# A change to a kernel

A Trainium2 kernel in Tile. Each change is traced through the code before it is run; then its result is given, and at the end why.

## The inputs

From the reference program:

~~~python
D_MODEL = 1024
BATCH = 1
SEQ = 1024
DEPTH = 1
EPS = 1e-6
D_FF = 2816
MLA_HEADS = 8
MLA_Q_RANK = 384
MLA_KV_RANK = 256
MLA_NOPE = 64
MLA_ROPE = 32
MLA_V = 64
MLA_THETA = 10000.0
MLA_WIDTH = MLA_HEADS * MLA_V
DIL_HEADS = 8
DIL_HEAD_DIM = 64
DIL_PATTERNS = ((128, 1), (512, 4), (2048, 16))
DIL_WIDTH = DIL_HEADS * DIL_HEAD_DIM
ROPE_THETA = 500000.0
ROPE_DIM = DIL_HEAD_DIM // 4
N_BRANCH = 2
Q_BLOCK = 128
NEG = -1e30
IN_SPLITS = (MLA_Q_RANK, MLA_KV_RANK, MLA_ROPE, DIL_WIDTH, DIL_WIDTH, DIL_WIDTH, N_BRANCH * D_MODEL)
IN_DIM = int(sum(IN_SPLITS))
kernel_name = 'hybrid_mla_dilated_macaron_block'
_drawn_inputs = setup_inputs
def setup_inputs(seed: int = 0) -> dict:
    key = jax.random.key(seed)
    ks = iter(jax.random.split(key, 32))
    def w(shape, fan_in):
        return jax.random.normal(next(ks), (DEPTH,) + shape, jnp.float32) * (fan_in ** -0.5)
    def gain(n):
        return 1.0 + 0.05 * jax.random.normal(next(ks), (DEPTH, n), jnp.float32)
    x = jax.random.normal(next(ks), (BATCH, SEQ, D_MODEL), jnp.float32)
    offset = jax.random.randint(next(ks), (BATCH, 1), 0, 4096, dtype=jnp.int32)
    positions = (offset + jnp.arange(SEQ, dtype=jnp.int32)[None, :]).astype(jnp.int32)
    return {
        'x': x,
        'positions': positions,
        'ffn1_pre_g': gain(D_MODEL),
        'ffn1_post_g': gain(D_MODEL),
        'ffn1_w_gate': w((D_MODEL, D_FF), D_MODEL),
        'ffn1_w_up': w((D_MODEL, D_FF), D_MODEL),
        'ffn1_w_down': w((D_FF, D_MODEL), D_FF),
        'mix_pre_g': gain(D_MODEL),
        'w_in': w((D_MODEL, IN_DIM), D_MODEL),
        'b_gate': 0.1 * jax.random.normal(next(ks), (DEPTH, N_BRANCH * D_MODEL), jnp.float32),
        'q_norm_g': gain(MLA_Q_RANK),
        'w_uq': w((MLA_Q_RANK, MLA_HEADS * (MLA_NOPE + MLA_ROPE)), MLA_Q_RANK),
        'kv_norm_g': gain(MLA_KV_RANK),
        'w_uk': w((MLA_KV_RANK, MLA_HEADS * MLA_NOPE), MLA_KV_RANK),
        'w_uv': w((MLA_KV_RANK, MLA_HEADS * MLA_V), MLA_KV_RANK),
        'w_branch_a': w((MLA_WIDTH, D_MODEL), MLA_WIDTH),
        'w_branch_b': w((DIL_WIDTH, D_MODEL), DIL_WIDTH),
        'w_out': w((D_MODEL, D_MODEL), D_MODEL),
        'mix_post_g': gain(D_MODEL),
        'ffn2_pre_g': gain(D_MODEL),
        'ffn2_post_g': gain(D_MODEL),
        'ffn2_w_gate': w((D_MODEL, D_FF), D_MODEL),
        'ffn2_w_up': w((D_MODEL, D_FF), D_MODEL),
        'ffn2_w_down': w((D_FF, D_MODEL), D_FF),
    }
def setup_inputs(seed=0):
    import zlib
    import numpy as np
    out = dict(_drawn_inputs(seed))
    spreads = {}
    factors = {'q_norm_g': 2.949, 'ffn2_post_g': 3.734}
    for name, (base, spread) in spreads.items():
        noise = np.random.default_rng([zlib.crc32(name.encode()), seed]).standard_normal(out[name].shape)
        drawn = base * np.exp(spread * noise) if base else spread * noise
        out[name] = __import__('jax').numpy.asarray(drawn.astype(out[name].dtype))
    for name, factor in factors.items():
        out[name] = (out[name] * factor).astype(out[name].dtype)
    return out
~~~

## The kernel

This version passes the check below. Parts that the changes do not touch are left out, as marked.

~~~python
import heapq
import math
import numpy as np
import concourse.bass as bass
import concourse.tile as tile
from concourse import mybir
F32 = mybir.dt.float32
F32R = mybir.dt.float32r
I32 = mybir.dt.int32
AF = mybir.ActivationFunctionType
ALU = mybir.AluOpType
AX = mybir.AxisListType
S = 1024
D = 1024
DFF = 2816
P = 128
NT = S // P
NK = D // P
# ... lines 19 to 30 left out
    for _ in range(n - 1):
# ... lines 32 to 44 left out
        for _ in range(n):
# ... lines 46 to 59 left out
def _constants():
# ... lines 61 to 76 left out
    c[:, C_SEL + P : C_MJ] = sel.T
    c[:, C_MJ : C_MJ + 4] = p // 32 == np.arange(4)[None, :]
    c[:, C_MJ + 4 : C_INV] = p % 4 == np.arange(4)[None, :]
    for o, theta, half in ((0, 10000.0, 16), (16, 500000.0, 8)):
        e = np.arange(half, dtype=np.float32) / np.float32(half)
        c[:, C_INV + o : C_INV + o + half] = np.float32(1.0) / np.power(np.float32(theta), e)
# ... lines 83 to 89 stand in the diff
class Tokens:
    def __init__(self, n):
        self.free, self.waiting = n, []
class Plan:
    LAG = 0.2
# ... lines 95 to 101 left out
    def spawn(self, gen, rank=5):
        self.alive.add(gen)
        self._at(self.now, lambda: self._step(gen, rank))
    def set(self, ev):
        ev.left -= 1
        if ev.left == 0:
            for fn in ev.waiting:
                self._at(self.now, fn)
            ev.waiting = []
    def release(self, tok, n=1):
        tok.free += n
        while tok.free > 0 and tok.waiting:
            tok.free -= 1
            self._at(self.now, heapq.heappop(tok.waiting)[2])
    def _step(self, gen, rank):
        while True:
# ... lines 118 to 123 left out
            if isinstance(w, Event):
                if w.left <= 0:
                    continue
                w.waiting.append(go)
# ... lines 128 to 144 left out
        _, _, (_, dur, write), go = heapq.heappop(q)
# ... lines 146 to 160 left out
def _build(tc, es, a, consts, out, dbg):
    nc = tc.nc
    sb = es.enter_context(tc.tile_pool(name="sb", bufs=1))
    pp = es.enter_context(tc.tile_pool(name="pp", bufs=1, space=bass.MemoryType.PSUM))
    dr = es.enter_context(tc.tile_pool(name="dr", bufs=1, space=bass.MemoryType.DRAM))
    V, A, G, T = nc.vector, nc.scalar, nc.gpsimd, nc.tensor
    load = nc.sync.dma_start
    plan = Plan()
    spawn = plan.spawn
# ... lines 170 to 174 left out
    def slot(shape, dt=F32, name="u"):
        return sb.tile(shape, dt, tag="u", bufs=NU, name=nm(name))
    def half_slot(shape, dt=F32, name="t"):
        return sb.tile(shape, dt, tag="t", bufs=4, name=nm(name))
    def small(shape, dt=F32, name="m", bufs=4):
        return sb.tile(shape, dt, tag=f"m_{name}", bufs=bufs, name=nm(name))
    def two_banks():
        return pp.tile([P, 2, 512], F32, tag="s", bufs=2, name=nm("s"))
    def bank():
        return pp.tile([P, 512], F32, tag="b", bufs=4, name=nm("b"))
    def keep(shape, dt=F32, name="c"):
        return sb.tile(shape, dt, tag=name, name=name)
    S2 = Tokens(2)
    B1 = Tokens(4)
    def pe(cols, fn):
        return ("pe", cols / 2400.0, fn)
    def act(n, fn):
        return ("act", 0.1 + n * 0.00085, fn)
    def dve(n, fn):
        return ("dve", 0.07 + n * 0.00105, fn)
    def dve2(n, fn):
        return ("dve", 0.07 + n * 0.00058, fn)
    def pool(n, fn):
        return ("pool", 0.15 + n * 0.0021, fn)
    def dma(kb, fn):
        return ("dma", kb / 350.0, fn)
    def mm(o, terms):
        n = len(terms)
        for i, (l, r) in enumerate(terms):
            T.matmul(o, l, r, start=(i == 0), stop=(i == n - 1))
    def three(ah, al, bh, bl):
        return [(ah, bh), (ah, bl), (al, bh)]
    cst = keep([P, C_END - C_MJ + P], F32, "cst")
    ident = cst[:, 0:P]
# ... lines 209 to 212 left out
        def write():
            v = small([P, 1], name="var")
            G.tensor_scalar(v, ssq, 1.0 / n, EPS, op0=ALU.mult, op1=ALU.add)
            r = small([P, 1], name="rstd")
            G.tensor_tensor(r, v, neg_half, op=ALU.pow)
            box.append(r)
# ... lines 219 to 232 left out
    def transpose_split(src, hi, lo, n=4, rows=P):
        yield B1
        box = []
        def tr():
            b = bank()
            for i in range(n):
                T.transpose(b[:rows, i * P : (i + 1) * P], src(i), ident)
            box.append(b[:rows, : n * P].rearrange("p (n c) -> p n c", c=P))
        yield pe(n * 256, tr)
        yield act(n * P, lambda: A.copy(hi, box[0]))
        yield dve(n * P, lambda: V.tensor_sub(lo, box[0], hi))
        plan.release(B1)
    def prenorm(src, g, X, t, rank, xn=None):
        bx, rs = [], []
# ... lines 247 to 255 left out
        hf, j = divmod(t, 4)
        xh, xl = X.half(hf)
        done = Event(2)
# ... lines 259 to 269 left out
    def store(dst, src, kb):
        yield dma(kb, lambda: load(dst, src))
    def postnorm(y, g, res_src, dst, t, box, junk, pool_cols, parts=1):
        bx, rs = [], []
# ... lines 274 to 282 left out
            def write():
                eng.tensor_mul(xn[:, cols], y[:, cols], g()[:, cols])
# ... lines 285 to 309 left out
    def split(src, hi, lo, n):
        yield act(n, lambda: A.copy(hi, src))
        yield pool(n, lambda: G.tensor_sub(lo, src, hi))
    class Box:
        pass
    def run_now(fn):
        fn()
        return
        yield
    NB = DFF // 256
    def ffn(X, wg, wu, wd, post, first, started=None):
# ... lines 321 to 327 left out
        def prep_gu():
            yield 2.0
            for b in range(NB):
# ... lines 331 to 344 left out
                for c in range(2):
                    for m in range(2):
# ... lines 347 to 351 left out
                        for kh in range(2):
                            ks = slice(4 * kh, 4 * kh + 4)
# ... lines 354 to 356 left out
        def prep_d():
            for b in range(NB):
                for c in range(2):
# ... lines 360 to 365 left out
                    def ld():
# ... lines 367 to 375 left out
        def epi(b, c, hf, bs):
            ps = bs.ps
            hb, ev = hid[b, c]
            cs = slice(512 * hf, 512 * hf + 512)
# ... lines 380 to 384 left out
            def mul():
                V.tensor_mul(bx.sg, ps[:, 1, :], bx.sg)
# ... lines 387 to 391 left out
        def gu():
            for b in range(NB):
# ... lines 394 to 398 left out
                for c, hf in order:
# ... lines 400 to 407 left out
                    for m in range(2):
                        wb, ev = ws[b, c, m]
                        yield ev
                        def write():
                            if m == 0:
                                bs.ps = two_banks()
                            wh, wl = wb.w
                            terms = []
                            for k in range(NK):
                                terms += three(wh[:, k, :], wl[:, k, :], X.h[hf][:, k, :], X.l[hf][:, k, :])
                            mm(bs.ps[:, m, :], terms)
# ... lines 419 to 422 left out
        def evac(b, t, n, ps, ev):
            ns = slice(512 * n, 512 * n + 512)
            if b == 0:
                if acc[t] is None:
                    acc[t] = slot([P, D], name="acc")
                yield act(512, lambda: A.copy(acc[t][:, ns], ps))
            else:
                yield dve(512, lambda: V.tensor_add(acc[t][:, ns], acc[t][:, ns], ps))
            plan.release(B1)
            plan.set(ev)
# ... lines 433 to 435 left out
        def down():
            yield first
            for b in range(NB):
                for c in range(2):
                    yield wds[b, c][1]
                for t in range(NT):
# ... lines 442 to 447 left out
                    ts = slice(t * P, (t + 1) * P)
                    for n in range(2):
                        ns = slice(512 * n, 512 * n + 512)
                        yield B1
                        bs = Box()
                        def write():
                            bs.ps = bank()
                            terms = []
                            for c in range(2):
                                hb, wb = hid[b, c][0], wds[b, c][0]
                                terms += three(hb.h[:, ts], hb.l[:, ts], wb.h[:, ns], wb.l[:, ns])
                            mm(bs.ps, terms)
                        yield pe(6 * 512, write)
                        spawn(evac(b, t, n, bs.ps, ev), 1)
# ... lines 462 to 465 left out
            plan.set(last_done)
        spawn(prep_gu(), 8)
        spawn(prep_d(), 8)
        spawn(gu(), 8)
        spawn(down(), 5)
# ... lines 471 to 480 stand in the diff
    oa_d = dr.tile([512, S], F32, name="oa_d")
    ob_d = dr.tile([512, S], F32, name="ob_d")
    w_in = a["w_in"]
    X1, Xm, X2 = XT(), XT(), XT()
    gb = {}
    def gain(key, src, n, factor=None):
        def fetch():
            t = slot([P, n], name=key)
            load(t, src[0:1, :].broadcast_to([P, n]))
            gb[key] = t
        yield dma(512, fetch)
        if factor is not None:
            yield dve2(n, lambda: V.tensor_scalar(gb[key], gb[key], factor, None, op0=ALU.mult))
    def begin():
        def one(t):
            bx = []
            def ld():
                xt = slot([P, D], name="x")
                load(xt, a["x"][t * P : (t + 1) * P, :])
                bx.append(xt)
            yield dma(512, ld)
# ... lines 502 to 519 left out
        bx = []
# ... lines 521 to 527 left out
    ct = keep(shp, F32, "ct")
    st = keep(shp, F32, "st")
    nst = keep(shp, F32, "nst")
    rot_ready = Event()
    def tables():
# ... lines 533 to 538 left out
        bx = Box()
# ... lines 540 to 565 left out
        for dst, shift in ((st, 0.0), (ct, math.pi / 2)):
# ... lines 567 to 574 left out
        plan.set(rot_ready)
    spawn(tables(), 4)
    ffn1_done = ffn(X1, a["ffn1_w_gate"], a["ffn1_w_up"], a["ffn1_w_down"], post1, rot_ready, tail1)
    def rope(x, t, o, f):
        hh = x.shape[1]
        cs = ct[:, t, o : o + f]
        sn, ns = st[:, t, o : o + f], nst[:, t, o : o + f]
        bc = [P, hh, f]
        def write():
            u = small([P, hh, 2, f], name="ru", bufs=2)
            w = small([P, hh, 2, f], name="rw", bufs=2)
            G.tensor_tensor(u, x, cs[:, None, None, :].broadcast_to([P, hh, 2, f]), op=ALU.mult)
            G.tensor_tensor(w[:, :, 0, :], x[:, :, 1, :], ns[:, None, :].broadcast_to(bc), op=ALU.mult)
            G.tensor_tensor(w[:, :, 1, :], x[:, :, 0, :], sn[:, None, :].broadcast_to(bc), op=ALU.mult)
            G.tensor_tensor(x, u, w, op=ALU.add)
        yield ("pool", 0.6 + hh * f * 6 * 0.0021, write)
    proj_tok = Tokens(2)
    proj_raw = Tokens(2)
    dil_ready = Event(6)
    gate_ready = [Event(4) for _ in range(8)]
    turns = [Event() for _ in range(15)]
    xm_free = [Event(), Event()]
# ... lines 597 to 612 stand in the diff
            else:
# ... lines 614 to 653 stand in the diff
            yield B1
            hf, j = divmod(t, 4)
            js = slice(j * P, (j + 1) * P)
            bs = Box()
            def write():
                bs.ps = bank()
                terms = []
                for k in range(NK):
                    wh, wl = bx.w[k // 4]
                    terms += three(Xm.h[hf][:, k, js], Xm.l[hf][:, k, js], wh[:, k % 4, :], wl[:, k % 4, :])
                mm(bs.ps[:, :256], terms)
            yield pe(24 * 256, write)
            spawn(evac(t, bs.ps), 4)
        plan.release(proj_tok, 2)
# ... lines 668 to 692 stand in the diff
                wh, wl = bx.w[c]
                if part == 0:
                    bs.ps = bank()
                n = 0
                k = part
                for l, r in three(wh[:, k, :], wl[:, k, :], Xm.h[hf][:, k, :], Xm.l[hf][:, k, :]):
                    T.matmul(bs.ps, l, r, start=(part == 0 and n == 0), stop=(part == 7 and n == 2))
# ... lines 700 to 720 stand in the diff
    def fillers():
# ... lines 722 to 740 stand in the diff
        def lg():
            load(gq[:, 0:384], a["q_norm_g"][0:1, :].broadcast_to([P, 384]))
            load(gq[:, 384:640], a["kv_norm_g"][0:1, :].broadcast_to([P, 256]))
        yield dma(50, lg)
        cn_tok = Tokens(4)
        def compress(c0, n, wn, wide, chunks, c_first):
            ws = []
            k0 = 0
            while k0 < NK:
                m = min(wn, NK - k0)
                bx = []
                yield dma(400, lambda: bx.append(raw_tile(w_in, 128 * k0, m, c0, wide)))
                hl = (slot([P, m, wide], F32R, "wch"), slot([P, m, wide], F32R, "wcl"))
                yield from split(bx[0], *hl, m * wide)
                ws.append(hl)
                k0 += m
            for _ in range(chunks):
                cth.append(slot([P, S], F32R, "cth"))
                ctl.append(slot([P, S], F32R, "ctl"))
            cns = [None] * NT
            cn_ready = [Event(4), Event(4)]
            def evac(t, ps):
                bx, rs = Box(), []
                def sq():
                    bx.cn = half_slot([P, n], name="cn")
                    bx.ssq = small([P, 1], name="ssq2")
                    A.activation(bx.cn, ps[:, :n], AF.Square, accum_out=bx.ssq)
                yield act(n + 100, sq)
                if wide > n:
                    yield act(32, lambda: A.copy(kr[:, t, :], ps[:, n:wide]))
                yield from rstd_steps(bx.ssq, n, rs)
                g = gq[:, c0 : c0 + n]
                yield dve(n, lambda: V.scalar_tensor_tensor(bx.cn, ps[:, :n], rs[0], g, op0=ALU.mult, op1=ALU.mult))
                plan.release(B1)
                cns[t] = bx.cn
                plan.set(cn_ready[t // 4])
# ... lines 777 to 782 stand in the diff
                yield from transpose_split(
                    lambda i: cns[4 * hf + i][:, c * P : (c + 1) * P],
                    cth[c_first + c][:, hs].rearrange("p (n c) -> p n c", c=P),
                    ctl[c_first + c][:, hs].rearrange("p (n c) -> p n c", c=P),
                )
                plan.set(ct_ready[hf])
# ... lines 789 to 792 left out
            for hf in range(2):
                for j in range(4):
                    t = 4 * hf + j
                    js = slice(j * P, (j + 1) * P)
                    yield Xm.ready[t]
                    yield cn_tok
                    yield B1
                    bs = Box()
                    def write():
                        bs.ps = bank()
                        terms = []
                        for k in range(NK):
                            wh, wl = ws[k // wn]
                            terms += three(Xm.h[hf][:, k, js], Xm.l[hf][:, k, js], wh[:, k % wn, :], wl[:, k % wn, :])
                        mm(bs.ps[:, :wide], terms)
                    yield pe(24 * wide, write)
                    spawn(evac(t, bs.ps), 3)
                ev = Event(chunks)
                for c in range(chunks):
                    spawn(turn(hf, c, ev), 3)
                spawn(free(ev), 3)
        yield from compress(0, 384, 2, 384, 3, 0)
        plan.set(latent_on)
        yield from compress(384, 256, 3, 288, 2, 3)
        wuq, wkv = [], []
        for c in range(3):
            bx = []
            def ld():
                r = slot([P, 768], name="raw")
                load(r, a["w_uq"][c * P : (c + 1) * P, :])
# ... lines 823 to 829 stand in the diff
            yield dma(512, lambda: bx.append(raw_tile(w, 0, 2, 0, 512)))
            hl = (slot([P, 2, 512], F32R, "wuh"), slot([P, 2, 512], F32R, "wul"))
# ... lines 832 to 928 stand in the diff
        plan.set(ev)
    p_tok = Tokens(3)
    pt_tok = Tokens(4)
    mla_done = Event(64)
    def mla_tile(h, hb, t, pb, pev):
        ts = slice(t * P, (t + 1) * P)
        qi = t % 2
        bx = Box()
        yield S2
        def sc():
            bx.s = two_banks()
            for n in range(2):
                ns = slice(512 * n, 512 * n + 512)
                mm(bx.s[:, n, :], three(hb.qT[0][:96, ts], hb.qT[1][:96, ts], hb.kT[0][:96, ns], hb.kT[1][:96, ns]))
# ... lines 943 to 947 left out
        yield dve(S, mxr)
        def ex():
            bx.p = slot([P, S], name="p")
# ... lines 951 to 959 left out
        done = Event(2)
        def part(kb):
# ... lines 962 to 977 left out
    def mla_pair(h, hb, pr, pb, pev, hev):
        yield pev[0]
        yield B1
        bx = Box()
        def pv(kb):
            if kb == 0:
                bx.po = bank()
            for k in range(4):
                for hl in range(2):
                    T.matmul(
                        bx.po[:, :256], hb.vv[:, 4 * kb + k, :], pb.pt[kb][hl][:, k, :],
                        start=(kb + k + hl == 0), stop=(kb == 1 and k == 3 and hl == 1),
# ... lines 990 to 996 left out
        def cp():
            bx.o = half_slot([64, 256], name="o")
            A.copy(bx.o, bx.po[64:128, :256])
        yield act(256, cp)
        yield dve(256, lambda: V.tensor_add(bx.o, bx.po[:64, :256], bx.o))
        plan.release(B1)
# ... lines 1003 to 1009 stand in the diff
        hbs = [Box() for _ in range(8)]
        spawn(mla_prep(0, hbs[0], ready[0]), 3)
        for h in range(8):
            yield ready[h]
# ... lines 1014 to 1019 left out
            for pr in range(4):
                pb = Box()
# ... lines 1022 to 1027 left out
                if pr == 1 and h < 7:
                    spawn(mla_prep(h + 1, hbs[h + 1], ready[h + 1]), 3)
            def fin(ev):
                yield ev
                plan.set(oa_done)
                if oa_done.left == 0:
                    plan.release(pd_tok)
            spawn(fin(hev), 3)
# ... lines 1036 to 1082 stand in the diff
            def ldv():
                vn = bx.v = half_slot([P, NT, 64], name="vd")
                if i == 0:
                    load(vn[:, 0:7, :], dv_d[64:960, cs].rearrange("(t p) c -> p t c", p=P))
                    load(vn[0:64, 7, :], dv_d[0:64, cs])
                    load(vn[64:128, 7, :], dv_d[960:1024, cs])
                else:
                    for c in range(4):
                        load(vn[:, 2 * c : 2 * c + 2, :], dv_d[:, cs].rearrange("(t p f) c -> p f t c", p=P, f=4)[:, c])
            yield dma(500, ldv)
            v = slot([P, NT, P], F32R, "vv")
            yield from split(bx.v, v[:, :, 0:64], v[:, :, 64:128], 512)
            hb.vv.append(v)
        plan.set(ev[1])
    def dil_score(h, hb, ev, set_tok):
        md = small([P, 2, 2, 8], name="md", bufs=2)
        hb.p = [[slot([P, 4, 256], name="p1") for _ in range(2)] for _ in range(2)]
        mev = [Event(4), Event(4)]
        negm = small([P, 2, 8], name="negd", bufs=2)
        def pairs(i, m):
            yield B1
            bx = []
            def sc():
                b = bank()
                bx.append(b)
                for u in range(2):
                    if i == 0:
# ... lines 1110 to 1112 left out
                        ks = slice(k0, k0 + 256)
                    else:
                        q0 = m + 512 * u
                        ql = hb.qs[:, q0 : q0 + 509 : 4]
                        ks = slice(m, S, 4)
# ... lines 1118 to 1130 left out
            ns = slice(2 * m, 2 * m + 2)
# ... lines 1132 to 1148 left out
        bx = Box()
# ... lines 1150 to 1194 left out
        hb.a23 = small([P, 8], name="a23", bufs=2)
# ... lines 1196 to 1205 left out
        bx = Box()
        bx.pt = {}
# ... lines 1208 to 1229 left out
        oT, tb = slot([P, S], name="oT"), None
# ... lines 1231 to 1323 left out
        hs = slice(512 * hf, 512 * hf + 512)
        bx = []
# ... lines 1326 to 1359 left out
        def evac(c, hf, ps):
            ob = []
            def cp():
                o = half_slot([P, 512], name="ya")
                A.copy(o, ps)
                ob.append(o)
            yield act(512, cp)
            plan.release(B1)
            yield dma(256, lambda: load(ya_d[P * c : P * c + P, 512 * hf : 512 * hf + 512], ob[0]))
            plan.set(ya_ready[hf, c])
# ... lines 1370 to 1379 left out
                    def write(k):
                        if k == 0:
                            bs.ps = bank()
                        for n, (l, r) in enumerate(three(wh[:, k, cs], wl[:, k, cs], Xo.h[hf][:, k, :], Xo.l[hf][:, k, :])):
                            T.matmul(bs.ps, l, r, start=(k == 0 and n == 0), stop=(k == 3 and n == 2))
# ... lines 1385 to 1390 left out
    def merge():
# ... lines 1392 to 1432 left out
        def epi(hf, c, bs, done):
            hs = slice(512 * hf, 512 * hf + 512)
            yield t_tok
            ga = []
            for br in range(2):
                def ld():
# ... lines 1439 to 1455 left out
        def branches():
            for hf, dd in blocks:
                for c in (2 * dd, 2 * dd + 1):
# ... lines 1459 to 1464 left out
                    bs, done = Box(), Event()
# ... lines 1466 to 1469 left out
                    def write():
                        bs.ps = bank()
                        wh, wl = wb.w
                        terms = []
                        for k in range(4):
                            terms += three(wh[:, k, :], wl[:, k, :], Xo.h[hf][:, 4 + k, :], Xo.l[hf][:, 4 + k, :])
                        mm(bs.ps, terms)
# ... lines 1477 to 1479 left out
        def evac(acc, first, ns, ps, ev):
            if first:
                yield act(512, lambda: A.copy(acc[:, ns], ps))
            else:
                yield dve(512, lambda: V.tensor_add(acc[:, ns], acc[:, ns], ps))
            plan.release(B1)
            plan.set(ev)
# ... lines 1487 to 1493 left out
        def outproj():
# ... lines 1495 to 1499 left out
            for hf, dd in blocks:
# ... lines 1501 to 1505 left out
                for j in range(4):
# ... lines 1507 to 1511 left out
                    for n in range(2):
                        ns = slice(512 * n, 512 * n + 512)
                        yield B1
                        bs = Box()
                        def write():
                            bs.ps = bank()
                            terms = []
                            for c in (2 * dd, 2 * dd + 1):
                                m, w = mts[hf, c][0].t, wod[hf, c][0]
                                terms += three(m[:, 0, js], m[:, 1, js], w.h[:, ns], w.l[:, ns])
                            mm(bs.ps, terms)
                        yield pe(6 * 512, write)
                        spawn(evac(acc[t], dd == 0, ns, bs.ps, ev), 2)
# ... lines 1525 to 1534 left out
    def post2(y, t):
# ... lines 1536 to 1538 left out
        yield from postnorm(y, lambda: gb["p2"], h2, out, t, [], lambda: gb["j2"], POOL2.__getitem__, 2 if t == NT - 1 else 1)
    def second():
        yield out_started
        ffn(X2, a["ffn2_w_gate"], a["ffn2_w_up"], a["ffn2_w_down"], post2, X2.ready[NT - 1])
# ... lines 1543 to 1549 stand in the diff
    "x", "positions", "ffn1_pre_g", "ffn1_post_g", "ffn1_w_gate", "ffn1_w_up", "ffn1_w_down",
    "mix_pre_g", "w_in", "b_gate", "q_norm_g", "w_uq", "kv_norm_g", "w_uk", "w_uv",
    "w_branch_a", "w_branch_b", "w_out", "mix_post_g",
    "ffn2_pre_g", "ffn2_post_g", "ffn2_w_gate", "ffn2_w_up", "ffn2_w_down",
]
def kernel(**inputs):
# ... lines 1556 to 1567 left out
    out = nc.dram_tensor("out_0_dram", (S, D), F32, kind="ExternalOutput").ap()
# ... lines 1569 to 1571 left out
    return np.asarray(r.results[0]["out_0_dram"]).reshape(1, S, D)
~~~

## The check

Each version is built for the chip and then run in the instruction-level simulator with its race detector on. The run must end, and the outputs must be finite and agree with the reference within bounds. A version can fail by a data race, a semaphore race, a deadlock, NaN or inf, wrong values, a read of memory that it has not written, or a refusal by the build. The simulator fills memory that was never written with NaN and refuses most reads of bytes that still belong to an earlier tile. Tile gives a tile its slot at its first write; tiles of one tag take their slots in the order in which the code first writes them, while other ready work may be reordered; a deadlock over slots is found when the kernel is built. The race detector takes semaphore waits and drains, with what follows from them, as order. Queue order serves between TensorE's matmuls and transposes, except in the row-tile case below; on another engine it does not order a compute instruction's write after an earlier compute instruction's read, whatever the distance. It also counts as data races, when nothing orders them, two engines on one PSUM bank and 32-partition quadrant, reads included; two matmuls from different row tiles of one tiling mode into one bank and quadrant; and two Pool instructions in which different Q7 cores both read or both write the same 16 partitions, the cores being counted from each operand's start partition. A wait on an engine's compute instruction covers its earlier compute instructions. Most reads of SBUF or PSUM bytes last written under another tensor's name are refused, padding included.

## Change 1, to the kernel above

~~~diff
--- before.py
+++ after.py
@@ -83,7 +83,7 @@
     return c
 POOL1, POOLM, POOL2 = [512] * 8, [512] * 8, [512] * 8
 GATES_FROM = 2
-HELD = 2
+HELD = 20
 class Event:
     def __init__(self, n=1):
         self.left, self.waiting = n, []
@@ -471,10 +471,12 @@
         return last_done
     h1 = dr.tile([S, D], F32, name="h1")
     h2 = dr.tile([S, D], F32, name="h2")
-    qn_d = dr.tile([S, 768], F32, name="qn_d")
-    kv_d = dr.tile([S, 1024], F32, name="kv_d")
-    dq_d = dr.tile([S, 512], F32, name="dq_d")
-    dk_d = dr.tile([S, 512], F32, name="dk_d")
+    qT_d = dr.tile([768, S], F32, name="qT_d")
+    kT_d = dr.tile([512, S], F32, name="kT_d")
+    kr_d = dr.tile([32, S], F32, name="kr_d")
+    va_d = dr.tile([S, 512], F32, name="va_d")
+    dqT_d = dr.tile([512, S], F32, name="dqT_d")
+    dkT_d = dr.tile([512, S], F32, name="dkT_d")
     dv_d = dr.tile([S, 512], F32, name="dv_d")
     lg_d = dr.tile([2 * D, S], F32, name="lg_d")
     ya_d = dr.tile([D, S], F32, name="ya_d")
@@ -597,16 +599,23 @@
     fill = [Box() for _ in range(14)]
     for f_ in fill:
         f_.ev, f_.w = [Event(), Event()], [None, None]
+    def columns(gi):
+        if gi < 2:
+            return 1696 + 256 * gi
+        if gi < 6:
+            return 672 + 512 * (gi % 2) + 256 * (gi // 2 - 1)
+        return 672 + 256 * gi
+    PIECES = ((0, 0, 0, 8), (0, 32, 8, 16), (0, 64, 16, 32), (1, 0, 32, 64))
     def filler_weights(gi):
         bx = fill[gi]
-        c0 = 672 + 256 * gi
+        c0 = columns(gi)
         rs = []
         for kh in range(2):
             yield proj_raw
             yield dma(512, lambda: rs.append(raw_tile(w_in, 512 * kh, 4, c0, 256)))
         for c in range(2):
             yield proj_tok
-            if gi < 6:
+            if gi < 2:
                 wh, wl = slot([P, 4, 256], F32R, "wh"), slot([P, 4, 256], F32R, "wl")
                 yield from split(rs[c], wh, wl, 1024)
                 plan.release(proj_raw)
@@ -614,40 +623,36 @@
                 wh, wl = slot([P, NK, P], F32R, "wh"), slot([P, NK, P], F32R, "wl")
                 for kh in range(2):
                     ks = slice(4 * kh, 4 * kh + 4)
-                    yield from split(rs[kh][:, :, c * P : (c + 1) * P], wh[:, ks, :], wl[:, ks, :], 512)
+                    if gi >= 6:
+                        yield from split(rs[kh][:, :, c * P : (c + 1) * P], wh[:, ks, :], wl[:, ks, :], 512)
+                        continue
+                    for cc, o, e0, e1 in PIECES:
+                        if cc == c:
+                            n = e1 - e0
+                            parts = [
+                                w[:, ks, o : o + 4 * n].rearrange("p k (h e) -> p k h e", e=n) for w in (wh, wl)
+                            ]
+                            src = rs[kh].rearrange("p k (h e) -> p k h e", e=64)[:, :, :, e0:e1]
+                            yield from split(src, *parts, 16 * n)
             bx.w[c] = (wh, wl)
             plan.set(bx.ev[c])
-        if gi >= 6:
+        if gi >= 2:
             plan.release(proj_raw, 2)
-    def dil_projection(gi, turn, nxt):
-        which, part = divmod(gi, 2)
-        dst = (dq_d, dk_d, dv_d)[which]
+    def v_projection(gi, turn, nxt):
         bx = fill[gi]
         yield turn
         for e in bx.ev:
             yield e
-        if gi == HELD:
-            yield kv_written
         done = Event(NT)
         def evac(t, ps):
             ob = []
             def cp():
                 o = half_slot([P, 256], name="pj")
-                if which == 0:
-                    A.mul(o, ps[:, :256], 0.125)
-                else:
-                    A.copy(o, ps[:, :256])
+                A.copy(o, ps[:, :256])
                 ob.append(o)
             yield act(256, cp)
             plan.release(B1)
-            o = ob[0]
-            if which < 2:
-                yield rot_ready
-                yield from rope(
-                    o.rearrange("p (h e) -> p h e", e=64)[:, :, 0:16].rearrange("p h (two f) -> p h two f", two=2),
-                    t, 16, 8,
-                )
-            yield dma(150, lambda: load(dst[t * P : (t + 1) * P, 256 * part : 256 * part + 256], o))
+            yield dma(150, lambda: load(dv_d[t * P : (t + 1) * P, 256 * gi : 256 * gi + 256], ob[0]))
             plan.set(done)
         for t in range(NT):
             yield Xm.ready[t]
@@ -668,25 +673,43 @@
         plan.set(nxt)
         yield done
         plan.set(dil_ready)
-    def gate_projection(gi, turn, nxt):
-        bx = fill[6 + gi]
-        def evac(c, hf, ps):
-            ob = []
-            def cp():
-                o = half_slot([P, 512], name="lg")
-                A.copy(o, ps)
-                ob.append(o)
-            yield act(512, cp)
+    tb, tb_ready = Box(), Event(2)
+    def rotary_rows():
+        yield latent_on
+        yield rot_ready
+        bx = Box()
+        def spread():
+            bx.n = slot([P, NT, P], name="rn")
+            tb.t = slot([P, S], name="tb")
+        yield from run_now(spread)
+        bc = [P, NT, 4, 8]
+        for o, n, src in ((0, 8, ct), (64, 4, nst), (96, 4, st)):
+            yield pool(NT * 8 * n, lambda: G.tensor_copy(
+                bx.n[:, :, o : o + 8 * n].rearrange("p t (h f) -> p t h f", f=8),
+                src[:, :, None, 16:24].broadcast_to([P, NT, n, 8]),
+            ))
+        for hf in range(2):
+            yield B1
+            bb = []
+            def tr():
+                b = bank()
+                for j in range(4):
+                    T.transpose(b[:, j * P : (j + 1) * P], bx.n[:, 4 * hf + j, :], ident)
+                bb.append(b)
+            yield pe(1024, tr)
+            yield act(512, lambda: A.copy(tb.t[:, 512 * hf : 512 * hf + 512], bb[0]))
             plan.release(B1)
-            r0 = 256 * gi + P * c
-            yield dma(256, lambda: load(lg_d[r0 : r0 + P, 512 * hf : 512 * hf + 512], ob[0]))
-            plan.set(gate_ready[gi])
+            plan.set(tb_ready)
+    def chunk_projection(gi, turn, nxt, evac):
+        bx = fill[gi]
         yield turn
         order = [(c, hf) for c in range(2) for hf in range(2)]
-        if gi == 7:
+        if gi == 13:
             order = [(c, hf) for hf in range(2) for c in range(2)]
         for q, (c, hf) in enumerate(order):
             yield bx.ev[c]
+            for t in range(4 * hf, 4 * hf + 4):
+                yield Xm.ready[t]
             yield B1
             bs = Box()
             def write(part):
@@ -700,21 +723,63 @@
                     n += 1
             for part in range(8):
                 yield pe(3 * 512, lambda: write(part))
-            spawn(evac(c, hf, bs.ps), 4)
-            if gi == 7 and q % 2 == 1:
+            spawn(evac(gi, c, hf, bs.ps), 4)
+            if gi == 13 and q % 2 == 1:
                 plan.set(xm_free[hf])
-            if q >= 2 or (gi < 7 and q == 1):
-                if q != 2 or gi == 7:
-                    plan.release(proj_tok)
+            if q == 3 or q == (2 if gi == 13 else 1):
+                plan.release(proj_tok)
         plan.set(nxt)
+    def gate_evac(gi, c, hf, ps):
+        ob = []
+        def cp():
+            o = half_slot([P, 512], name="lg")
+            A.copy(o, ps)
+            ob.append(o)
+        yield act(512, cp)
+        plan.release(B1)
+        r0 = 256 * (gi - 6) + P * c
+        yield dma(256, lambda: load(lg_d[r0 : r0 + P, 512 * hf : 512 * hf + 512], ob[0]))
+        plan.set(gate_ready[gi - 6])
+    qk_done = [Event(4) for _ in range(6)]
+    def qk_evac(gi, c, hf, ps):
+        dst, scale = ((dqT_d, 0.125), (dkT_d, 1.0))[gi % 2]
+        hs = slice(512 * hf, 512 * hf + 512)
+        r0 = 256 * (gi // 2 - 1)
+        rows = dst[r0 : r0 + 256, hs].rearrange("(h e) c -> h e c", e=64)
+        bx = Box()
+        def cp():
+            bx.o = half_slot([P, 512], name="pj")
+            A.mul(bx.o, ps, scale)
+        yield act(512, cp)
+        if c == 0:
+            def swap():
+                bx.x = half_slot([P, 512], name="pj")
+                A.mul(bx.x[64:96, :], ps[32:64, :], scale)
+                A.mul(bx.x[96:128, :], ps[0:32, :], scale)
+            yield act(1100, swap)
+            plan.release(B1)
+            yield tb_ready
+            yield pool(512, lambda: G.tensor_mul(bx.o[0:64, :], bx.o[0:64, :], tb.t[0:64, hs]))
+            yield dve(512, lambda: V.tensor_mul(bx.x[0:64, :], bx.x[64:128, :], tb.t[64:128, hs]))
+            yield pool(512, lambda: G.tensor_add(bx.o[0:64, :], bx.o[0:64, :], bx.x[0:64, :]))
+        else:
+            plan.release(B1)
+        def st_():
+            for cc, o, e0, e1 in PIECES:
+                if cc == c:
+                    load(rows[:, e0:e1, :], bx.o[o : o + 4 * (e1 - e0), :])
+        yield dma(256, st_)
+        plan.set(qk_done[gi])
+        if qk_done[gi].left == 0:
+            plan.set(dil_ready)
     def filler_prep():
         yield tail1
         for gi in range(14):
             if gi == 1:
                 yield latent_on
                 plan.release(proj_tok, 2)
-            if gi == HELD + 1:
-                yield kv_stored
+            if gi == HELD:
+                yield m2_done
             if gi == 6:
                 yield gates_on
             yield from filler_weights(gi)
@@ -722,19 +787,22 @@
         plan.set(turns[0])
         for gi in range(14):
             yield turns[gi]
-            if gi < 6:
-                spawn(dil_projection(gi, turns[gi], turns[gi + 1]), 7)
+            if gi < 2:
+                spawn(v_projection(gi, turns[gi], turns[gi + 1]), 7)
             else:
-                spawn(gate_projection(gi - 6, turns[gi], turns[gi + 1]), 7)
+                spawn(chunk_projection(gi, turns[gi], turns[gi + 1], gate_evac if gi >= 6 else qk_evac), 7)
     spawn(filler_prep(), 7)
     latent_on = Event()
     mla_half, gates_on = Event(), Event()
     pd_tok = Tokens(0)
     spawn(fillers(), 7)
+    spawn(rotary_rows(), 6)
     kr = keep([P, NT, 32], F32, "kr")
     cth, ctl = [], []
     ct_ready = [Event(5), Event(5)]
-    kv_stored, kv_written = Event(NT), Event()
+    kr_ready, m2_done = Event(NT), Event()
+    pair_ready, rope_ready, v_ready = [Event(4) for _ in range(4)], Event(6), Event(NT)
+    v_written = Event()
     def latent():
         yield ffn1_done
         gq = sb.tile([P, 640], F32, tag="gq", name="gq")
@@ -777,6 +845,7 @@
                 if wide > n:
                     yield rot_ready
                     yield from rope(kr[:, t, :].rearrange("p (h two f) -> p h two f", h=1, two=2), t, 0, 16)
+                    plan.set(kr_ready)
             def turn(hf, c, ev):
                 yield cn_ready[hf]
                 hs = slice(512 * hf, 512 * hf + 512)
@@ -823,7 +892,13 @@
                 bx.append(r)
             yield dma(400, ld)
             hl = (slot([P, 768], F32R, "wuh"), slot([P, 768], F32R, "wul"))
-            yield from split(bx[0], *hl, 768)
+            src = bx[0].rearrange("p (h e) -> p h e", e=96)
+            for o, e0, e1 in ((0, 0, 64), (512, 64, 96)):
+                n = e1 - e0
+                yield from split(
+                    src[:, :, e0:e1],
+                    *[w[:, o : o + 8 * n].rearrange("p (h e) -> p h e", e=n) for w in hl], 8 * n,
+                )
             wuq.append(hl)
         for w in (a["w_uk"], a["w_uv"]):
             bx = []
@@ -832,97 +907,145 @@
             yield from split(bx[0], *hl, 1024)
             wkv.append(hl)
         qscale = 96.0**-0.5
-        def evac_q(t, qt, n, ps, ev):
-            ns = slice(384 * n, 384 * n + 384)
-            yield act(384, lambda: A.mul(qt[:, ns], ps[:, :384], qscale))
+        halves = [slice(512 * hf, 512 * hf + 512) for hf in range(2)]
+        def product(cols, moving):
+            yield B1
+            bs = Box()
+            def write():
+                bs.ps = bank()
+                terms = []
+                for f in moving:
+                    terms += three(*f)
+                mm(bs.ps[:, :cols], terms)
+            yield pe(3 * len(moving) * cols, write)
+            return bs.ps
+        def keep_rows(ps, scale, stores, evs):
+            bx = []
+            def cp():
+                o = half_slot([P, 512], name="o")
+                A.mul(o, ps, scale)
+                bx.append(o)
+            yield act(512, cp)
             plan.release(B1)
-            plan.set(ev)
-        def evac_k(t, kt, n, ps, ev):
-            yield act(512, lambda: A.copy(kt[:, 512 * n : 512 * n + 512], ps))
-            plan.release(B1)
-            plan.set(ev)
-        def store(t, qt, kt, ev):
-            yield ev
-            yield rot_ready
+            def st_():
+                for dst, r0, r1 in stores:
+                    load(dst, bx[0][r0:r1, :])
+            yield dma(256, st_)
+            for e in evs:
+                plan.set(e)
+        def q_rope(hf):
+            qr = slot([P, 4, 256], name="qr")
+            ready = Event(4)
+            def turned(j, ps):
+                yield act(256, lambda: A.mul(qr[:, j, :], ps[:, :256], qscale))
+                plan.release(B1)
+                yield rot_ready
+                yield from rope(qr[:, j, :].rearrange("p (h two f) -> p h two f", h=8, two=2), 4 * hf + j, 0, 16)
+                plan.set(ready)
+            for j in range(4):
+                ts = slice((4 * hf + j) * P, (4 * hf + j + 1) * P)
+                ps = yield from product(256, [
+                    (cth[c][:, ts], ctl[c][:, ts], wuq[c][0][:, 512:768], wuq[c][1][:, 512:768]) for c in range(3)
+                ])
+                spawn(turned(j, ps), 3)
+            def rest():
+                yield ready
+                for i in range(2):
+                    yield B1
+                    bb = []
+                    def tr():
+                        b = bank()
+                        for j in range(4):
+                            T.transpose(b[:, j * P : (j + 1) * P], qr[:, j, P * i : P * i + P], ident)
+                        bb.append(b)
+                    yield pe(1024, tr)
+                    rows = qT_d[384 * i : 384 * i + 384, halves[hf]].rearrange("(h e) c -> h e c", e=96)
+                    yield from keep_rows(bb[0], 1.0, [(rows[:, 64:96, :], 0, P)], [rope_ready])
+            spawn(rest(), 3)
+        def q_rows(i, hf):
+            ps = yield from product(512, [
+                (wuq[c][0][:, P * i : P * i + P], wuq[c][1][:, P * i : P * i + P], cth[c][:, halves[hf]], ctl[c][:, halves[hf]])
+                for c in range(3)
+            ])
+            rows = qT_d[192 * i : 192 * i + 192, halves[hf]].rearrange("(h e) c -> h e c", e=96)
+            spawn(keep_rows(ps, qscale, [(rows[:, 0:64, :], 0, P)], [pair_ready[i]]), 3)
+        def k_rows(i, hf):
+            wh, wl = wkv[0]
+            ps = yield from product(512, [
+                (wh[:, c, P * i : P * i + P], wl[:, c, P * i : P * i + P], cth[3 + c][:, halves[hf]], ctl[3 + c][:, halves[hf]])
+                for c in range(2)
+            ])
+            spawn(keep_rows(ps, 1.0, [(kT_d[P * i : P * i + P, halves[hf]], 0, P)], [pair_ready[i]]), 3)
+        def v_tile(t):
             ts = slice(t * P, (t + 1) * P)
-            yield from rope(
-                qt.rearrange("p (h e) -> p h e", e=96)[:, :, 64:96].rearrange("p h (two f) -> p h two f", two=2),
-                t, 0, 16,
-            )
-            def st_():
-                load(qn_d[ts, :], qt)
-                load(kv_d[ts, :], kt)
-            yield dma(900, st_)
-            plan.set(kv_stored)
-            plan.release(qk_tok)
-        qk_tok = Tokens(2)
-        for t in range(NT):
-            yield ct_ready[t // 4]
-            yield qk_tok
-            ts = slice(t * P, (t + 1) * P)
-            qt = slot([P, 768], name="qt")
-            kt = slot([P, 1024], name="kt")
-            ev = Event(4)
-            for n in range(2):
+            wh, wl = wkv[1]
+            ps = yield from product(512, [
+                (cth[3 + c][:, ts], ctl[3 + c][:, ts], wh[:, c, :], wl[:, c, :]) for c in range(2)
+            ])
+            spawn(keep_rows(ps, 1.0, [(va_d[ts, :], 0, P)], [v_ready]), 3)
+        def k_rope():
+            yield kr_ready
+            for hf in range(2):
                 yield B1
-                bs = Box()
-                def wq2():
-                    bs.ps = bank()
-                    ns = slice(384 * n, 384 * n + 384)
-                    terms = []
-                    for c in range(3):
-                        wh, wl = wuq[c]
-                        terms += three(cth[c][:, ts], ctl[c][:, ts], wh[:, ns], wl[:, ns])
-                    mm(bs.ps[:, :384], terms)
-                yield pe(9 * 384, wq2)
-                spawn(evac_q(t, qt, n, bs.ps, ev), 3)
-            for n in range(2):
-                yield B1
-                bs = Box()
-                def wk2():
-                    bs.ps = bank()
-                    terms = []
-                    for c in range(2):
-                        wh, wl = wkv[n]
-                        terms += three(cth[3 + c][:, ts], ctl[3 + c][:, ts], wh[:, c, :], wl[:, c, :])
-                    mm(bs.ps, terms)
-                yield pe(6 * 512, wk2)
-                if t == NT - 1 and n == 0:
-                    plan.set(kv_written)
-                spawn(evac_k(t, kt, n, bs.ps, ev), 3)
-            spawn(store(t, qt, kt, ev), 3)
+                bx = Box()
+                def tr():
+                    b = bank()
+                    for j in range(4):
+                        T.transpose(b[:32, j * P : (j + 1) * P], kr[:, 4 * hf + j, :], ident)
+                    bx.b = b
+                yield pe(1024, tr)
+                def cp():
+                    bx.o = half_slot([32, 512], name="o")
+                    A.copy(bx.o, bx.b[:32, :])
+                yield act(512, cp)
+                plan.release(B1)
+                yield dma(64, lambda: load(kr_d[:, halves[hf]], bx.o))
+                plan.set(rope_ready)
+        spawn(k_rope(), 4)
+        for hf in range(2):
+            yield ct_ready[hf]
+            yield from q_rope(hf)
+            yield from q_rows(0, hf)
+            yield from k_rows(0, hf)
+            for t in range(4 * hf, 4 * hf + 4):
+                yield from v_tile(t)
+        plan.set(v_written)
+        for i in range(1, 4):
+            for hf in range(2):
+                yield from q_rows(i, hf)
+                yield from k_rows(i, hf)
+        plan.set(m2_done)
+        plan.release(proj_tok, 2)
     spawn(latent(), 5)
     oa_done = Event(8)
     nat_tok = Tokens(1)
+    QKSUB = (dve, dve)
     def mla_prep(h, hb, ev):
+        yield pair_ready[h // 2]
+        yield rope_ready
         for which in range(2):
             yield nat_tok
             bx = Box()
             def ld():
-                bx.n = slot([P, NT, 96], name="nat")
+                bx.n = slot([96, S], name="nat")
                 if which == 0:
-                    load(bx.n, qn_d[:, 96 * h : 96 * h + 96].rearrange("(t p) c -> p t c", p=P))
+                    load(bx.n, qT_d[96 * h : 96 * h + 96, :])
                 else:
-                    load(bx.n[:, :, 0:64], kv_d[:, 64 * h : 64 * h + 64].rearrange("(t p) c -> p t c", p=P))
-                    G.tensor_copy(bx.n[:, :, 64:96], kr)
-            yield dma(600, ld)
+                    load(bx.n[0:64, :], kT_d[64 * h : 64 * h + 64, :])
+                    load(bx.n[64:96, :], kr_d)
+            yield dma(512, ld)
             tt = [slot([P, S], F32R, "qkT") for _ in range(2)]
             if which == 0:
                 hb.qT = tt
             else:
                 hb.kT = tt
-            for hf in range(2):
-                hs = slice(512 * hf, 512 * hf + 512)
-                yield from transpose_split(
-                    lambda i: bx.n[:, 4 * hf + i, :],
-                    tt[0][:96, hs].rearrange("p (n c) -> p n c", c=P),
-                    tt[1][:96, hs].rearrange("p (n c) -> p n c", c=P),
-                    rows=96,
-                )
+            yield act(S, lambda: A.copy(tt[0][:96, :], bx.n))
+            yield QKSUB[which](S, lambda: (V if QKSUB[which] is dve else G).tensor_sub(tt[1][:96, :], bx.n, tt[0][:96, :]))
             plan.release(nat_tok)
+        yield v_ready
         def ldv():
             hb.vn = half_slot([P, NT, 64], name="vn")
-            load(hb.vn, kv_d[:, 512 + 64 * h : 512 + 64 * h + 64].rearrange("(t p) c -> p t c", p=P))
+            load(hb.vn, va_d[:, 64 * h : 64 * h + 64].rearrange("(t p) c -> p t c", p=P))
         yield dma(400, ldv)
         hb.vv = slot([P, NT, P], F32R, "vv")
         yield from split(hb.vn, hb.vv[:, :, 0:64], hb.vv[:, :, 64:128], 512)
@@ -1003,7 +1126,7 @@
         yield dma(100, lambda: load(oa_d[64 * h : 64 * h + 64, 256 * pr : 256 * pr + 256], bx.o))
         plan.set(hev)
     def mla():
-        yield kv_stored
+        yield v_written
         yield proj_tok
         yield proj_tok
         ready = [Event() for _ in range(8)]
@@ -1036,47 +1159,24 @@
     spawn(mla(), 2)
     ob_done = Event(8)
     dc = Box()
+    KDSUB = dve
     def dil_prep(h, hb, ev):
         cs = slice(64 * h, 64 * h + 64)
         bx = Box()
         def ldq():
-            bx.q = half_slot([P, NT, 64], name="qd")
-            load(bx.q, dq_d[:, cs].rearrange("(t p) c -> p t c", p=P))
+            bx.q = slot([64, S], name="qd")
+            load(bx.q, dqT_d[cs, :])
         def ldk():
-            bx.k = slot([P, NT, 2, 64], name="kd")
+            bx.k = slot([P, S], name="kd")
             for i in range(2):
-                load(bx.k[:, :, i], dk_d[:, cs].rearrange("(t p) c -> p t c", p=P))
-        yield dma(500, ldq)
-        yield dma(1000, ldk)
+                load(bx.k[64 * i : 64 * i + 64, :], dkT_d[cs, :])
+        yield dma(256, ldq)
+        yield dma(512, ldk)
         hb.qs, hb.kh, hb.kl = (slot([P, S], F32R, n) for n in ("qs", "kh", "kl"))
-        done = Event(4)
-        def turn(i, hf):
-            hs = slice(512 * hf, 512 * hf + 512)
-            yield B1
-            bb = []
-            def tr():
-                b = bank()
-                for j in range(4):
-                    t = 4 * hf + j
-                    if i == 0:
-                        T.transpose(b[:64, j * P : (j + 1) * P], bx.q[:, t, :], ident)
-                    else:
-                        T.transpose(b[:, j * P : (j + 1) * P], bx.k[:, t].rearrange("p i c -> p (i c)"), ident)
-                bb.append(b)
-            yield pe(1024, tr)
-            b = bb[0]
-            if i == 0:
-                yield act(512, lambda: A.copy(hb.qs[0:64, hs], b[:64, :]))
-                yield dve(512, lambda: V.tensor_sub(hb.qs[64:128, hs], b[:64, :], hb.qs[0:64, hs]))
-            else:
-                yield act(512, lambda: A.copy(hb.kh[:, hs], b))
-                yield dve(512, lambda: V.tensor_sub(hb.kl[:, hs], b, hb.kh[:, hs]))
-            plan.release(B1)
-            plan.set(done)
-        for i in range(2):
-            for hf in range(2):
-                spawn(turn(i, hf), 3)
-        yield done
+        yield act(S, lambda: A.copy(hb.qs[0:64, :], bx.q))
+        yield dve(S, lambda: V.tensor_sub(hb.qs[64:128, :], bx.q, hb.qs[0:64, :]))
+        yield act(S, lambda: A.copy(hb.kh, bx.k))
+        yield KDSUB(S, lambda: (V if KDSUB is dve else G).tensor_sub(hb.kl, bx.k, hb.kh))
         plan.set(ev[0])
         hb.vv = []
         for i in range(2):
@@ -1543,7 +1643,7 @@
     spawn(second(), 5)
     plan.run()
     if dbg is not None:
-        for nme, src in dict(h1=h1, h2=h2, qn=qn_d, kv=kv_d, dq=dq_d, dk=dk_d, dv=dv_d, lg=lg_d, oa=oa_d, ob=ob_d).items():
+        for nme, src in dict(h1=h1, h2=h2, qT=qT_d, kT=kT_d, kr=kr_d, va=va_d, dqT=dqT_d, dkT=dkT_d, dv=dv_d, lg=lg_d, oa=oa_d, ob=ob_d).items():
             if nme in dbg:
                 load(dbg[nme], src)
 _INS = [
~~~

### Trace

1. Hunks in order.
 - `HELD = 20`: planner constant only.
 - DRAM tiles: `qn_d, kv_d, dq_d, dk_d` go; `qT_d [768,S]`, `kT_d [512,S]`, `kr_d [32,S]`, `va_d [S,512]`, `dqT_d` and `dkT_d [512,S]` come.
 - `columns`, `PIECES`, `filler_weights`: new column order; tag `u` weights.
 - `v_projection`: groups 0 and 1 only.
 - `rotary_rows`: slots `rn` and `tb`, two banks. `chunk_projection`, `gate_evac`, `qk_evac`: banks `b`, half slots `pj` and `lg`.
 - `filler_prep`, `fillers`: dispatch, and `m2_done` for `kv_stored`.
 - `latent`: split `wuq`, products into DRAM, new events, one extra `plan.release(proj_tok, 2)`.
 - `mla_prep`, `dil_prep`: loads already transposed, no PE work. `dbg`: names.

2. Columns. The split widths put dq at 672, dk at 1184, dv at 1696, gates at 2208. `columns(0)`=1696 and `columns(1)`=1952. Groups 2 to 5 give 672, 1184, 928, 1440. `columns(6)`=672+1536=2208. In `qk_evac`, `gi % 2` picks q for 2 and 4, k for 3 and 5, and `gi // 2 - 1` gives part 0, 0, 1, 1. The two agree.

3. Row order of a group. For c=0 the pieces fill weight columns 0-31 (elements 0-7 of four heads), 32-63 (8-15) and 64-127 (16-31); for c=1, 0-127 (32-63). All 128 columns of each chunk are written. The store takes `bx.o[o : o + 4 * (e1 - e0), :]`, head-major, into `rows[:, e0:e1, :]`, 4 heads by n by 512. Counts match: 32, 32, 64 and 128 rows. The source is 2-D and the destination 3-D, with equal element order. Would the DMA builder want equal shapes? No printed line settles that, and the Trainium skill does not say; it stays a small residual.

4. Rotation. With x1 in rows 0-31 and x2 in 32-63, `bx.x[64:96]` gets x2 and `bx.x[96:128]` gets x1. In `rn`, columns 0-63 are cos (n=8), 64-95 `nst`, 96-127 `st`, each by head then f of 8; all 128 are written before `T.transpose(b[:, j * P : (j + 1) * P], bx.n[:, 4 * hf + j, :], ident)`. Rows 0-31 become x1·cos − x2·sin and rows 32-63 x2·cos + x1·sin, the same as `rope`. Both halves carry `scale`. `bx.x[0:64]` is written by the DVE product before Pool reads it.

5. Engine rules there. Is `V.tensor_mul(bx.x[0:64, :], bx.x[64:128, :], tb.t[64:128, hs])` an instruction with inputs in two quadrants? Both inputs start at 64, so the Trainium skill's hang condition on the VectorE page is not met. Pool operands all start at partition 0, so core k keeps partitions 16k onwards in each operand, and none is in PSUM. ScalarE reads `ps[32:64]` and `ps[0:32]`, 32-row pieces on quadrant starts, into SBUF. `plan.release(B1)` comes after both reads.

6. Event counts. `dil_ready` is 6: two from `v_projection`, four from `qk_done[2..5]`, each of those reaching zero after four evacuations. `gate_ready[gi - 6]` gets four. `tb_ready` 2: two halves. `kr_ready` 8: once per t under `if wide > n`. `pair_ready[i]` 4: q and k, two halves. `rope_ready` 6: `rest` sets two per half, so 4, and `k_rope` sets 2. `v_ready` 8. All close. `turned` sets `ready` four times per half.

7. MLA arithmetic. `wuq` columns 0-511 hold nope by head (64 each), 512-767 rope by head (32 each). `q_rows(i)` gives two heads and stores them at `qT_d[192 * i : ...]` elements 0-63; `q_rope` block i gives four heads at `qT_d[384 * i : ...]` elements 64-95. Every row of 768 is written. `qscale` is applied once on each path. In `mla_prep` the 96 rows are q's `96 * h`, or `kT_d` rows `64 * h` plus `kr_d`; the element order agrees. `va_d` column `64 * h` takes uv through `wkv[1]`. `k_rope` uses `b[:32, ...]` from a [128,32] input, so the shapes hold, and ScalarE reads only those 32 rows.

8. Reads before writes. `mla_prep` yields `pair_ready[h // 2]`, `rope_ready` and then `v_ready` before its loads are emitted; `dil_prep`'s gate lines are partly left out, but `dil_ready` still counts each group, after the store is emitted. Since Tile records dependencies in emission order, the DRAM reads follow their writes.

9. `dil_prep`: `qs[0:64]` is the high part from the transposed q, `qs[64:128]` the difference; `kd` holds k in both 64-row halves, as the former doubled transpose did. The DVE inputs `bx.q` and `hb.qs[0:64]` both start at 0.

10. Late binding. The lambdas using `o, n, src`, `i`, `which` and `hf` run while their generator is suspended at that yield. `keep_rows` has its own `bx`. `evac` in `v_projection` takes `gi` from its own call. No stale value arises.

11. Half slots (tag `t`, 4). `qk_evac` for c=0 now holds two, `o` then `x`. Could `o, x, o, x` wait on `tb` while `tb` waits for a bank whose evacuation needs a half slot? `rotary_rows` starts on `latent_on` at rank 6; group 1's weights load only after `yield latent_on`, and group 2's products follow group 1's 24·256·8 columns at rank 7. `tb` should thus be emitted well before the first `qk_evac`. Could three `cn` tiles and one `o` block `x`? That needs group 2 evacuating during the second `compress`, which outranks it, and group 1 alone is about 20 µs of PE. Unlikely, though not excluded.

12. Slots (tag `u`). Old latent phase: 10 latent, 6 `wuq`, 4 `wkv`, 4 `qt/kt`, fillers 8, raw 2: 34. New: 10+6+4, `qr` 2, `tb` and `rn` 2, fillers 8, raw 2: also 34. MLA now starts at `v_written`, with 18 of the 20 latent and weight slots still live. But `mla` yields `proj_tok` twice first; the fillers at rank 7 seldom return tokens while the latent rows run, and `plan.release(proj_tok, 2)` after `m2_done` supplies the pair. From then on tokens total 4+2−2=4, against 2 before, so four more weight slots, plus `tb` and `qd`, lie beside MLA. Meanwhile the latent 20 are finished. `NU` is left out, so the total against it cannot be formed. This is the main open risk, and it would be a slot deadlock at build.

13. Tokens. `chunk_projection` releases at q=1 and q=3 (q=2 and 3 for group 13), two per group against two taken. Raw tokens: two taken, `plan.release(proj_raw, 2)` for groups from 2. With `HELD = 20` the wait in `filler_prep` is never taken. No wait on the removed `kv_stored`, `kv_written` or `qk_tok` remains in the printed lines.

14. Weighing. Arithmetic, counts and operand rules close. The riskiest new access is the half-slot pair in `qk_evac` with its read of `tb.t`, closed by `yield tb_ready` and the earlier start of `rotary_rows`. What remains is the unseen slot budget (deadlock) and, less, the unequal DMA shapes (refusal). Neither is shown to fail, so the forecast is a pass, with deadlock next.

Verdict before the run: it passes the check (chance of passing: 64 in 100).

### Result

The version deadlocked.

~~~text
DeadlockException: Deadlock detected!
Tile wl_905_6448 (needed by I-6456, InstTensorTensor from kernel.py::312) is waiting for a slot of tag 'u' of pool 'sb' (bufs=30); all of that tag's slots are held by cth_686_5099, cth_688_5101, cth_690_5103, cth_777_5618, cth_779_5620, ctl_687_5100, ctl_689_5102, ctl_691_5104, ctl_778_5619, ctl_780_5621, raw_894_6389, raw_899_6414, tb_751_5494, wh_854_6153, wh_877_6269, wh_888_6357, wh_904_6447, wl_855_6154, wl_878_6270, wl_889_6358, wuh_864_6190, wuh_879_6272, wuh_885_6334, wuh_892_6382, wuh_900_6424, wul_865_6191, wul_880_6273, wul_886_6335, wul_893_6383, wul_901_6425.
Tile b_919_6533 (needed by I-6534, InstMatmult from kernel.py::204) is waiting for a slot of tag 'b' of pool 'pp' (bufs=4); all of that tag's slots are held by b_902_6441, b_909_6464, b_911_6484, b_915_6510.
If the tiles on a line above must be live at the same time, raise bufs= for their tag or give some of them another tag.
  line 1669, in kernel: with tile.TileContext(nc) as tc:
~~~

## Trying a fix

Step 12 names this risk but not its source. On the `u` line, the 30 held tiles are 10 `cth`/`ctl`, 10 `wuh`/`wul`, `tb_751`, four `wh`, three `wl` and two `raw`; `wl_905` would be the 31st, and `qr` still has to follow in that tag's order. The `b` line's four banks are likely products waiting to be read into such a blocked tile. Formerly `HELD = 2` kept group 3's weights out until `kv_stored`; `HELD = 20` disables the wait altogether, so fillers fill four pairs beside the latent weights. The repair here restores a gate at an existing group, 2. Idle fillers then return tokens early, so `mla` must wait for `m2_done` as well, and the extra pair released there would put four more slots beside MLA.

~~~diff
--- before.py
+++ after.py
@@ -84,5 +84,5 @@
 POOL1, POOLM, POOL2 = [512] * 8, [512] * 8, [512] * 8
 GATES_FROM = 2
-HELD = 20
+HELD = 2
 class Event:
     def __init__(self, n=1):
@@ -1016,5 +1016,4 @@
                 yield from k_rows(i, hf)
         plan.set(m2_done)
-        plan.release(proj_tok, 2)
     spawn(latent(), 5)
     oa_done = Event(8)
@@ -1127,5 +1126,5 @@
         plan.set(hev)
     def mla():
-        yield v_written
+        yield m2_done
         yield proj_tok
         yield proj_tok
~~~

Before `m2_done` only groups 0 and 1 have weights. With group 0 finished the count is at most 20 latent, 4 filler, `tb`, 2 `qr` and one raw, 28 of 30. Both groups return four tokens, two for `mla` and two for the fillers, as before the change. Left over are `tb` beside MLA and `qd` in tag `u`, one slot each against left-out counts; another slot deadlock is the main risk. Chance of passing: 62 in 100.

The patched version deadlocked.

~~~text
DeadlockException: Deadlock detected!
Tile ya_2310_13327 (needed by I-13328, InstTensorCopy from kernel.py::1463) is waiting for a slot of tag 't' of pool 'sb' (bufs=4); all of that tag's slots are held by ga_2298_13276, ga_2301_13283, ga_2303_13301, ga_2307_13311.
Tile b_2318_13384 (needed by I-13385, InstMatmult from kernel.py::1483) is waiting for a slot of tag 'b' of pool 'pp' (bufs=4); all of that tag's slots are held by b_2299_13278, b_2309_13323, b_2311_13335, b_2315_13364.
If the tiles on a line above must be live at the same time, raise bufs= for their tag or give some of them another tag.
  line 1668, in kernel: with tile.TileContext(nc) as tc:
~~~

### A second try, on top of the first

The first fault is gone: the `u` line is absent and the build reaches the merge. A fault in tag `t` now shows. Its four half slots are held by four `ga` tiles, likely two `epi` calls with one per branch. `ya_2310` is the copy `A.copy(o, ps)` in branch a's `evac`; it waits for one of them. Its product likely keeps one of the four `b` banks, and `b_2318`, the next branch a product, waits for a bank. The `ga` readers likely need products or `ya_d` rows queued behind it. Only timing kept merge and branch a apart, and the change moved it. The repair tried here hands all `ya` stores out before any `epi` starts. `branches` is that place: inside `epi` the wait could hold banks. `lg` copies use tag `t` alike, so the gates are awaited too.

~~~diff
--- before.py
+++ after.py
@@ -1554,4 +1554,9 @@
             plan.set(ev)
         def branches():
+            for e in gate_ready:
+                yield e
+            for i in range(2):
+                for k in range(8):
+                    yield ya_ready[i, k]
             for hf, dd in blocks:
                 for c in (2 * dd, 2 * dd + 1):
~~~

With every `ya` and `lg` store emitted before `branches` makes an `epi`, the `ga` tiles can no longer stand ahead of those copies in tag `t`, so banks keep turning over. The waits are on 16 `ya_ready` events, whose keys follow the printed `evac`, and on eight gate events. Risks: left-out code may make branch a depend on the merge, merge weights may hold `u` slots longer, or `ya_ready` may be out of scope. A later slot fault may also appear. Chance of passing: 62 in 100.

The patched version passed the check.

The run confirms that both patches together build and pass; the patched version was not run on a chip. They cure both faults for the check, probably with more order than needed: sixteen `ya_ready` and eight `gate_ready` waits before the first block put the products of `branches` after all those stores in the order in which the code emits them. MLA's start at `v_written` is given up. "the change moved it" is unproven, since the first patch moved timing too. Where `epi` starts was guessed. The release, `mla` and gate hunks were not tested alone.

## Why change 1 failed

The deciding rule is from the message: a tile without a free slot waits, and a cycle of such waits stops the build.

Before the change `if gi == HELD + 1: yield kv_stored` protected the latent phase. Once group 1 had finished, that phase needed 10 latent, 10 `wuh`/`wul`, 4 filler and 4 `qt`/`kt` slots, 28 in all.

The second fault follows the same rule in tag `t`. Banks are taken through `B1`, but the printed lines show no token that every user of a half slot takes: `cn_tok` bounds the `cn` tiles, `epi` takes `t_tok`, whose count is left out, and the printed `evac` that makes `ya` takes none. What the readers of `ga` wait for is in left-out lines, so that side of the cycle is inferred. An evacuation that has a bank may therefore still wait for a tile of tag `t`. If the holders of that tag need a later product, neither side moves.

On a chip. The build stops while the instructions are being ordered, so no program exists and nothing reaches a chip.

On a chip. The build stops while the instructions are being ordered, so no program exists and nothing reaches a chip.

The trace in hindsight. Step 12 went wrong at "Old latent phase: 10 latent, 6 `wuq`, 4 `wkv`, 4 `qt/kt`, fillers 8, raw 2: 34". It gave the old kernel eight filler slots without applying the wait on `kv_stored`, which left four and no `raw` once group 1 had finished. The equality "also 34" hid the growth.

Step 13 saw that the `HELD = 20` wait "is never taken" but did not carry it back. Step 12 counted "4+2−2=4, against 2 before" and looked for harm only beside MLA. The patched version drops that release and is back at 4−2=2; no run tested whether the four extra slots alone would have failed.

Step 12 did name a slot deadlock as the main open risk, so the kind was seen and the place missed. Step 11 asked the right question of the half slots, but only for `qk_evac`. The same question about `ga` and `ya` in the merge was not asked, and the second run stopped there, after the first patch had changed the order too.

Step 8 is also inexact, without bearing on the deadlock: `mla_prep` emits its q and k loads after `pair_ready` and `rope_ready` but before `yield v_ready`, which guards only the load from `va_d`.

To carry over. When a change disables a hold on a prefetch loop, recount the live slots of the shared tag in each phase with the hold applied before and absent after, and match every token release in the changed code with a take. Where a tag has no token that all its users take, as the printed lines suggest for the half slots, recheck each phase that shares it whenever the order moves.
